# A change to a kernel

A Trainium2 kernel in raw Bass. Each change is traced through the code before it is run; then its result is given, and at the end why.

## The inputs

From the reference program:

~~~python
D_MODEL = 1024
BATCH = 1
SEQ = 256
DEPTH = 2
DEC_BATCH = 1
DEC_SEQ = 1024
PAST_LEN = 512
GRID_W = 64
MLA_HEADS = 4
QK_NOPE = 128
QK_ROPE = 64
V_HEAD = 128
Q_RANK = 256
KV_RANK = 128
MLA_WIDTH = MLA_HEADS * V_HEAD
CONV_GROUPS = 4
CONV_WIDTH = 256
CONV_K = 3
CMLP_GROUPS = 4
CMLP_WIDTH = 256
CHUNK = 128
MIX_WIDTH = MLA_WIDTH + CONV_WIDTH + CMLP_WIDTH
IN_WIDTH = Q_RANK + KV_RANK + QK_ROPE + 3 * CONV_WIDTH + 2 * CMLP_WIDTH
N_EXPERTS = 16
EC_FACTOR = 2
EXPERT_FF = D_MODEL // 2
ROPE_BASE = 10000.0
EPS = 1e-6
Q_BLOCK = 128
kernel_name = "hybrid_mla_conv_gmlp_ec_diffusion_step"
_drawn_inputs = setup_inputs
def setup_inputs(seed: int = 0) -> dict:
    key = jax.random.key(seed)
    ks = jax.random.split(key, 26)
    f32 = jnp.float32
    def nrm(k, shape, scale):
        return jax.random.normal(k, shape, f32) * scale
    return {
        "x_prompt": nrm(ks[0], (BATCH, SEQ, D_MODEL), 1.0),
        "x_sample": nrm(ks[1], (DEC_BATCH, DEC_SEQ, D_MODEL), 1.0),
        "cache_ckv": nrm(ks[2], (DEC_BATCH, DEPTH, PAST_LEN, KV_RANK), 1.0),
        "cache_krope": nrm(ks[3], (DEC_BATCH, DEPTH, PAST_LEN, QK_ROPE), 1.0),
        "c": nrm(ks[4], (DEC_BATCH, D_MODEL), 1.0),
        "c_ctx": nrm(ks[5], (D_MODEL,), 1.0),
        "w_ada": nrm(ks[6], (DEPTH, D_MODEL, 6 * D_MODEL), 0.5 * D_MODEL ** -0.5),
        "b_ada": nrm(ks[7], (DEPTH, 6 * D_MODEL), 0.02),
        "norm1_g": 1.0 + nrm(ks[8], (DEPTH, D_MODEL), 0.05),
        "norm2_g": 1.0 + nrm(ks[9], (DEPTH, D_MODEL), 0.05),
        "w_in": nrm(ks[10], (DEPTH, D_MODEL, IN_WIDTH), D_MODEL ** -0.5),
        "q_norm_g": 1.0 + nrm(ks[11], (DEPTH, Q_RANK), 0.05),
        "kv_norm_g": 1.0 + nrm(ks[12], (DEPTH, KV_RANK), 0.05),
        "w_uq": nrm(ks[13], (DEPTH, Q_RANK, MLA_HEADS * (QK_NOPE + QK_ROPE)), Q_RANK ** -0.5),
        "w_ukv": nrm(ks[14], (DEPTH, KV_RANK, MLA_HEADS * (QK_NOPE + V_HEAD)), KV_RANK ** -0.5),
        "conv_w": nrm(ks[15], (DEPTH, CONV_K, CONV_WIDTH), CONV_K ** -0.5),
        "spatial_w": nrm(ks[16], (DEPTH, CMLP_GROUPS, CHUNK, CHUNK), CHUNK ** -0.5),
        "spatial_b": 1.0 + nrm(ks[17], (DEPTH, CMLP_GROUPS, CHUNK), 0.1),
        "w_out": nrm(ks[18], (DEPTH, MIX_WIDTH, D_MODEL), MIX_WIDTH ** -0.5),
        "w_router": nrm(ks[19], (DEPTH, D_MODEL, N_EXPERTS), D_MODEL ** -0.5),
        "w_gate": nrm(ks[20], (DEPTH, N_EXPERTS, D_MODEL, EXPERT_FF), D_MODEL ** -0.5),
        "w_up": nrm(ks[21], (DEPTH, N_EXPERTS, D_MODEL, EXPERT_FF), D_MODEL ** -0.5),
        "w_down": nrm(ks[22], (DEPTH, N_EXPERTS, EXPERT_FF, D_MODEL), EXPERT_FF ** -0.5),
        "final_norm_g": 1.0 + nrm(ks[23], (D_MODEL,), 0.05),
    }
def setup_inputs(seed=0):
    import zlib
    import numpy as np
    out = dict(_drawn_inputs(seed))
    spreads = {}
    factors = {'cache_ckv': 7.129, 'cache_krope': 8.0, 'norm2_g': 3.54, 'q_norm_g': 8.0}
    for name, (base, spread) in spreads.items():
        noise = np.random.default_rng([zlib.crc32(name.encode()), seed]).standard_normal(out[name].shape)
        drawn = base * np.exp(spread * noise) if base else spread * noise
        out[name] = __import__('jax').numpy.asarray(drawn.astype(out[name].dtype))
    for name, factor in factors.items():
        out[name] = (out[name] * factor).astype(out[name].dtype)
    return out
~~~

## The kernel

This version passes the check below. Parts that the changes do not touch are left out, as marked.

~~~python
from contextlib import ExitStack
import numpy as np
import concourse.bass as bass
from concourse import mybir
F32 = mybir.dt.float32
U32 = mybir.dt.uint32
ALU = mybir.AluOpType
ACT = mybir.ActivationFunctionType
AX = mybir.AxisListType.X
P = 128
DEPTH, D = 2, 1024
NP, NS, PAST = 256, 1024, 512
T = NP + NS
NT = T // P
PT = NP // P
KD = D // P
HEADS, NOPE, ROPE, VH = 4, 128, 64, 128
QR, KVR = 256, 128
E, FF = 16, 512
CAP_P, CAP_S = 2 * NP // E, 2 * NS // E
SLOTS = CAP_P + CAP_S
# ... lines 22 to 27 left out
CONV_BLOCKS = [("gc0", 2, 0), ("xc0", 2, 256), ("gc1", 2, 128), ("xc1", 2, 384), ("gb0", 3, 0), ("gb1", 3, 128)]
NC = len(CONV_BLOCKS)
# ... lines 30 to 39 left out
def rounds_of(n):
    return 1 if ITEMS[n][1] is PROMPT_TILES else 3
ROUND_AT = [0]
for _n in range(NI):
    ROUND_AT.append(ROUND_AT[-1] + 2 * rounds_of(_n))
ROUNDS = ROUND_AT[-1]
UV_CHUNKS = [(1, 0), (1, 1), (0, 0), (0, 1), (2, 0), (2, 1), (0, 2), (0, 3), (1, 2), (1, 3), (2, 2), (2, 3)]
# ... lines 47 to 52 stand in the diff
    def done(self, ins):
# ... lines 54 to 65 left out
def backbone(nc, x_prompt, x_sample, cache_ckv, cache_krope, c, c_ctx, w_ada, b_ada, norm1_g, norm2_g, w_in,
             q_norm_g, kv_norm_g, w_uq, w_ukv, conv_w, spatial_w, spatial_b, w_out, w_router, w_gate, w_up,
             w_down, final_norm_g, rope_cos, rope_sin, rope_cos_t, rope_sin_t, y_prompt, y_sample, new_ckv, new_krope):
    x_dram = nc.dram_tensor("x_dram", (T, D), F32, kind="Internal").ap()
    xn_dram = nc.dram_tensor("xn_dram", (T, D), F32, kind="Internal").ap()
    mod_dram = nc.dram_tensor("mod_dram", (DEPTH, 2, 6 * D), F32, kind="Internal").ap()
    with ExitStack() as ctx:
        def sb(name, shape, dt=F32):
            return ctx.enter_context(nc.sbuf_tensor(name, shape, dt))
        def sem(name):
            return ctx.enter_context(nc.semaphore(name))
        ring = sb("ring", [P, 3, 4096])
        r1 = sb("r1", [P, 10240])
        lat = sb("lat", [P, 6144])
        r2 = sb("r2", [P, 9216])
        mix = sb("mix", [P, KD, T])
        cos = sb("cos", [P, NS])
# ... lines 83 to 90 stand in the diff
        scale2_all = sb("scale2_all", [P, DEPTH, 2, KD])
        w_r_all = sb("w_r_all", [P, DEPTH, KD, E])
        gkv_all = sb("gkv_all", [P, DEPTH, KVR])
        cos_tok = sb("cos_tok", [P, NT - PT, ROPE])
# ... lines 95 to 117 left out
        c_rows = sb("c_rows", [16, P])
        c_t = sb("c_t", [P, 16])
        PS = ctx.enter_context(nc.psum_tensor("PS", [P, 8, 512], F32))
        def psum(bank, n, rows=P):
# ... lines 122 to 127 stand in the diff
        CKVT = r1[:, 7680:7680 + KEYS].rearrange("p (k c) -> p k c", c=KVR)
# ... lines 129 to 137 stand in the diff
        aff = lat[0:E, 0:T]
        top_v = lat[0:E, 1280:1280 + SLOTS]
        top_f = lat[0:E, 1440:1440 + SLOTS]
        XT = [r2[:, D * i:D * (i + 1)] for i in range(4)]
# ... lines 142 to 163 left out
        XD = [r2[:, D * i:D * (i + 1)] for i in range(2)]
# ... lines 165 to 167 left out
        H2 = [r2[:, D * (7 + i):D * (8 + i)].rearrange("p (k t) -> p k t", k=KD) for i in range(2)]
        XS = r2[:, 0:D]
        XST = [r2[:, 2048 + 1280 * i:3328 + 1280 * i].rearrange("p (k s) -> p k s", k=KD) for i in range(2)]
        SG = r2[:, 4608:5248].rearrange("p (b s) -> p b s", b=4)
# ... lines 172 to 178 stand in the diff
                for u, (_, w) in enumerate(W_IN_UNITS)]
        W_UQN = ring[:, 1, 0:1024].rearrange("p (k n) -> p k n", k=2)
        W_UQR = ring[:, 1, 1024:1536].rearrange("p (k n) -> p k n", k=2)
        W_UKV = ring[:, 1, 1536:2560]
# ... lines 183 to 186 left out
        W_D = ring[:, 2, :].rearrange("p (k n) -> p k n", k=4)
        consts_landed = sem("consts_landed")
        ident_zero = sem("ident_zero")
        ident_ready = sem("ident_ready")
# ... lines 191 to 200 stand in the diff
        vec_ready = sem("vec_ready")
        xt_landed = [sem(f"xt_landed{i}") for i in range(4)]
# ... lines 203 to 223 left out
        conv_summed = sem("conv_summed")
# ... lines 225 to 247 left out
        pt_ready = sem("pt_ready")
# ... lines 249 to 255 left out
        xd_landed = [sem(f"xd_landed{i}") for i in range(2)]
# ... lines 257 to 294 left out
        ye_added = sem("ye_added")
# ... lines 296 to 305 left out
        def at(layer, per_layer, n):
            return layer * per_layer + n
        x_tiles = x_dram.rearrange("(t p) d -> t p d", p=P)
# ... lines 309 to 316 stand in the diff
        w_g_src = w_gate.rearrange("l e (k p) n -> l e p k n", p=P)
        w_u_src = w_up.rearrange("l e (k p) n -> l e p k n", p=P)
# ... lines 319 to 337 stand in the diff
            for l in range(DEPTH):
                sp.wait_ge(gate_summed, l * E + 1)
                unit(0, (W_IN[0], w_in_src[l, :, :, 0:448]))
# ... lines 341 to 347 stand in the diff
                for k in range(2):
# ... lines 349 to 357 stand in the diff
                    sp.wait_ge(gate_summed, l * E + e + 1)
                    unit(0, (W_G, w_g_src[l, e]))
                    sp.wait_ge(up_summed, l * E + e + 1)
                    unit(1, (W_U, w_u_src[l, e]))
                    sp.wait_ge(down_summed, l * E + e + 1)
# ... lines 363 to 368 stand in the diff
                               pattern=[[-1, P]], channel_multiplier=1).then_inc(ident_ready, 1)
# ... lines 370 to 402 stand in the diff
                                         (raw_kr[:, :, ROPE:P], cache_krope[0, l].rearrange("(t p) d -> p t d", p=P))):
                            pool.dma_start(dst, src).then_inc(cache_landed, 16)
                        pool.dma_start(SPW, spatial_w[l].rearrange("g p q -> p g q")).then_inc(sp_landed, 16)
                pool.wait_ge(latnorm_ready, at(l, NT, PT))
# ... lines 407 to 412 stand in the diff
                        .then_inc(g_landed, 16)
                pool.dma_start(g2s, mod_dram[l, 1:2, 5 * D:6 * D].to_broadcast([P, D])).then_inc(g_landed, 16)
                for j in range(4):
                    pool.dma_start(g2p[32 * j:32 * j + 32, :],
                                   mod_dram[l, 0:1, 5 * D + 256 * j:5 * D + 256 * (j + 1)].to_broadcast([32, 256]))\
                        .then_inc(g_landed, 16)
# ... lines 419 to 425 stand in the diff
                for t in range(NT):
                    pool.wait_ge(xo_ready, at(l, NT, t + 1))
                    pool.dma_start(x_tiles[t], XO[t % 2]).then_inc(xo_stored[t % 2], 16)
# ... lines 429 to 454 left out
                with pool.Fori(0, E // 2) as ee:
                    for par in range(2):
# ... lines 457 to 468 left out
                        pool.indirect_dma_start(x_quarters, bass.IndirectOffsetOnAxis(scol[:, 1:2], 0), YEP, None,
                                                compute_op=ALU.add).then_inc(ye_added, 16)
                        pool.wait_ge(ys_ready, l * E + e + 2)
                        stand_alone()
                        pool.indirect_dma_start(x_dram, bass.IndirectOffsetOnAxis(scol[:, 0:1], 0), YES, None,
                                                compute_op=ALU.add).then_inc(ye_added, 16)
                pool.wait_ge(ye_added, l * (32 * E) + 32 * E + 32)
# ... lines 476 to 479 left out
            pool.dma_start(g1[:, 0, :], final_norm_g[None, :].to_broadcast([P, D])).then_inc(fg_landed, 16)
            for t in range(2):
                pool.dma_start(XD[t % 2], x_tiles[t]).then_inc(fx_landed[t % 2], 16)
            for t in range(NT):
                pool.wait_ge(fy_ready, t + 1)
                dst = y_prompt[0, t * P:(t + 1) * P, :] if t < PT else y_sample[0, (t - PT) * P:(t - PT + 1) * P, :]
                pool.dma_start(dst, XO[t % 2]).then_inc(fy_stored[t % 2], 16)
                if t + 2 < NT:
                    pool.dma_start(XD[t % 2], x_tiles[t + 2]).then_inc(fx_landed[t % 2], 16)
            for s in range(2):
                pool.wait_ge(fy_stored[s], 16 * NT // 2)
            pool.wait_ge(ctx_stored, 32 * DEPTH)
        @block.tensor
        def _(pe):
            for signal in (gate_summed, up_summed, down_summed):
                pe.sem_inc(signal, 1)
            pe.wait_ge(ident_ready, 4)
# ... lines 497 to 519 stand in the diff
                    pe.wait_ge(xn_ready, at(l, NT, t + 1))
                    if t >= 2:
# ... lines 522 to 527 left out
                def turn_latents(t):
                    pe.wait_ge(latnorm_ready, at(l, NT, t + 1))
                    if t >= 2:
                        pe.wait_ge(lt_copied, at(l, NT, t - 1))
                    ckv = CKVP[:, t, :] if t < PT else CKVL[t % 2]
# ... lines 533 to 539 stand in the diff
                    if t + 1 < NT:
# ... lines 541 to 586 left out
                for b, (name, u, c0) in enumerate(CONV_BLOCKS):
# ... lines 588 to 601 left out
                    if b < 4:
                        for m in (2 * b, 2 * b + 1):
# ... lines 604 to 607 left out
                            g, half = m // 2, m % 2
# ... lines 609 to 611 left out
                    else:
                        for r in ((0, 1) if b == 4 else (2, 3, 4)):
# ... lines 614 to 622 left out
                            if r >= 2:
# ... lines 624 to 626 left out
                                for j in range(4):
                                    m = 4 * (r - 2) + j
                                    src = W_UQN[:, m % 2, (m // 2) * P:(m // 2 + 1) * P] if m < 8 else \
# ... lines 630 to 686 left out
                def rotary_scores(n, c):
# ... lines 688 to 690 left out
                    for slot in range(2):
                        rows = slice(ROPE * slot, ROPE * (slot + 1))
                        ins = pe.matmul(psum(3 * slot + c, w), QP[rows, ITEMS[n][0], q], KR[rows, keys],
# ... lines 694 to 699 stand in the diff
                    k = turned(n, slot, r)
                    pe.wait_ge(exp_done, at(l, 2 * NI, 2 * n + slot + 1))
                    if k > 1:
# ... lines 703 to 708 stand in the diff
                    ins.then_inc(p_turned, 1)
                def times_values(n, slot, r):
                    if n < 0 or r >= rounds_of(n):
                        return
                    p, t = ITEMS[n]
                    pe.wait_ge(pt_ready, at(l, ROUNDS, turned(n, slot, r)))
# ... lines 715 to 726 left out
                def turn_out(n):
# ... lines 728 to 732 left out
                    pe.wait_ge(pt_ready, at(l, ROUNDS, done))
# ... lines 734 to 738 left out
                def value_heads(m):
# ... lines 740 to 743 left out
                    pe.matmul(psum(m % 6, tn), W_UKV[:, h * 256 + NOPE:(h + 1) * 256], mix[:, h, t0:t0 + tn],
                              start=True, stop=True).then_inc(uvh_summed, 1)
# ... lines 746 to 751 stand in the diff
                    scores(n, 0, 0)
# ... lines 753 to 770 left out
                    turn(n - 1, 1, 2)
# ... lines 772 to 778 stand in the diff
                value_heads(0)
# ... lines 780 to 871 left out
                with pe.Fori(0, E // 2) as ee:
                    for par in range(2):
# ... lines 874 to 904 left out
                        for n in range(2):
                            for k in range(4):
                                ins = pe.matmul(psum(4 + n, 512), HID[:, k, 0:CAP_S], W_D[:, k, n * 512:(n + 1) * 512],
                                                start=(k == 0), stop=(k == 3))
                        ins.then_inc(down_summed, 1)
        @block.scalar
# ... lines 911 to 922 stand in the diff
                mod_t, vec_t = mod_all[:, l, :], vec_all[:, l, :]
                scale1, scale2 = scale1_all[:, l, :, :], scale2_all[:, l, :, :]
                def root_mean_square(dst, src, scratch, t):
                    own.done(act.activation(scratch, src, ACT.Square, accum_out=ss_act[:, t:t + 1]))
                    return act.activation(dst, ss_act[:, t:t + 1], ACT.Sqrt, bias=eps[:, :], scale=1.0 / D)
                def x_stats(t):
                    uses = (3, 3, 2, 2)[t % 4]
                    act.wait_ge(xt_landed[t % 4], at(l, 16 * uses, 16 * (t // 4 + 1)))
                    root_mean_square(ss[:, t:t + 1], XT[t % 4], junk, t).then_inc(ss_ready, 1)
                def modulate_x(t):
                    g = 0 if t < PT else 1
                    act.wait_ge(h_turned, at(l, NT, t + 1))
                    for k in range(KD // 2):
                        ins = act.activation(hT[:, k, t * P:(t + 1) * P], PS[:, 2 * (t % 2), k * P:(k + 1) * P],
                                             ACT.Identity, bias=mod_t[:, g * 48 + k:g * 48 + k + 1],
                                             scale=scale1[:, g, k:k + 1])
# ... lines 939 to 945 stand in the diff
                        x_stats(t + 2)
# ... lines 947 to 951 left out
                    own.done(act.activation(junk_kv, PS[:, 4 + t % 2, QR:QR + KVR], ACT.Square,
                                            scale=float(KVR) ** -0.5, accum_out=ss_lat[:, t, 1:2]))
                    act.activation(rms_lat[:, t, :], ss_lat[:, t, :], ACT.Sqrt, bias=eps[:, :])\
                        .then_inc(latstat_ready, 1)
                for t in range(NT):
                    act.wait_ge(uv_summed, at(l, NT, t + 1))
                    act.activation(UV[:, t, :], psum(t % 4, 512), ACT.Copy).then_inc(uv_copied, 1)
                    if t == 2:
                        act.wait_ge(sp_turned, at(l, 1, 1))
                        act.activation(WST, psum(6, 512), ACT.Copy).then_inc(sp_ready, 1)
                    if t == 3:
                        act.wait_ge(cache_turned, at(l, 1, 1))
                        act.activation(CKV[:, NP:NP + PAST], psum(7, 512), ACT.Copy).then_inc(cache_ready, 1)
# ... lines 965 to 971 left out
                for b in (0, 2):
                    act.wait_ge(conv_summed, at(l, NC, b + 1))
                    act.activation(Y[b // 2], psum_wide(0, T), ACT.Copy).then_inc(gc_copied, 1)
# ... lines 975 to 1032 left out
                copy_out(NI - 2)
                for m in (2, 4, 6, 8):
# ... lines 1035 to 1040 stand in the diff
                        root_mean_square(ss[:, s:s + 1], XO[s % 2], junk_d, s).then_inc(ss2_ready, 1)
                    t = s - 1
                    if 0 <= t < NT:
# ... lines 1044 to 1047 left out
                        for k in range(KD // 2):
                            ins = act.activation(H2[t % 2][:, k, :], PS[:, 4 + k // 4, (k % 4) * P:(k % 4 + 1) * P],
                                                 ACT.Identity, bias=mod_t[:, g * 48 + 24 + k:g * 48 + 25 + k],
                                                 scale=scale2[:, g, k:k + 1])
# ... lines 1052 to 1060 left out
                    if 0 <= t < NT:
                        act.wait_ge(aff_turned, at(l, NT, t + 1))
                        act.activation(aff[:, t * P:(t + 1) * P], psum(7, P, E), ACT.Copy).then_inc(afft_ready, 1)
# ... lines 1064 to 1077 left out
                with act.Fori(0, E // 2) as ee:
                    for par in range(2):
                        e = ee * 2 + par
                        act.wait_ge(gate_summed, l * E + e + 2)
                        for b in range(2):
                            src = PS[:, b, :].rearrange("p (b s) -> p b s", b=2)[:, :, 0:SLOTS]
# ... lines 1084 to 1092 left out
        def _(dve):
            own = Steps(dve, dve_own)
            dve.sem_inc(ys_ready, 1)
            dve.sem_inc(yp_ready, 1)
            for j in range(4):
# ... lines 1098 to 1116 stand in the diff
                def normalise_x(t):
                    dve.wait_ge(ss_ready, at(l, NT, t + 1))
                    step(dve.reciprocal(rstd[:, t:t + 1], ss[:, t:t + 1]))
                    dve.tensor_scalar(XT[t % 4], XT[t % 4], rstd[:, t:t + 1], None, ALU.mult).then_inc(xn_ready, 1)
# ... lines 1121 to 1128 left out
                def copy_latents(t):
                    dve.wait_ge(lt_turned, at(l, NT, t + 1))
                    c0 = t * P if t < PT else t * P + PAST
                    for k in range(2):
# ... lines 1133 to 1138 stand in the diff
                for t in range(NT):
# ... lines 1140 to 1151 left out
                    dve.tensor_copy(KPE[:, t, :], PS[:, 4 + t % 2, QR + KVR:448]).then_inc(latnorm_ready, 1)
# ... lines 1153 to 1166 left out
                dve.tensor_copy(KPD[:, :, ROPE:P], KPE[:, 0:PT, :]).then_inc(rope_ready, 1)
                def spatial(m):
                    g, half = m // 2, m % 2
# ... lines 1170 to 1177 left out
                for cg in range(2):
# ... lines 1179 to 1181 left out
                    dve.wait_ge(conv_summed, at(l, NC, 2 * cg + 2))
                    dve.tensor_tensor(z, y, psum_wide(3, T), ALU.mult).then_inc(xc_used, 1)
# ... lines 1184 to 1198 left out
                for cg in range(2):
                    dve.wait_ge(conv_summed, at(l, NC, 5 + cg))
                    dve.tensor_tensor(mix[:, 4 + cg, :], Y[cg], psum_wide(3 * cg, T), ALU.mult).then_inc(gb_used, 1)
                def rotate(p):
                    x = QP[:, p, NP:T]
                    dve.wait_ge(qp_copied, at(l, 2, p + 1))
                    step(dve.stream_shuffle(SHUF, x, [(i + 16) % 32 for i in range(32)]))
# ... lines 1206 to 1211 stand in the diff
                dve.wait_ge(qp_ready, at(l, 2, 1))
                rotate(1)
                def row_max(n, slot):
# ... lines 1215 to 1225 left out
                    dve.tensor_scalar(nmax[:, c:c + m], pmax[:, c:c + m], -SCALE, None, ALU.mult).then_inc(max_ready, 1)
                def copy_turned(n, slot, r):
                    if n < 0 or r >= rounds_of(n):
                        return
                    dve.wait_ge(p_turned, at(l, ROUNDS, turned(n, slot, r)))
                    if n:
                        dve.wait_ge(o_summed, at(l, 2 * NI, 2 * (n - 1) + slot + 1))
                    dve.tensor_copy(PTr[slot][:, 4 * r:4 * r + 4, :], psum(6, 512).rearrange("p (k q) -> p k q", q=P))\
                        .then_inc(pt_ready, 1)
# ... lines 1235 to 1252 left out
                def copy_value_heads(m):
                    c, h = UV_CHUNKS[m]
# ... lines 1255 to 1260 stand in the diff
                    invert_sum(n - 1, 0)
# ... lines 1262 to 1264 left out
                    row_max(n, 0)
# ... lines 1266 to 1272 stand in the diff
                copy_turned(n, 0, 1)
# ... lines 1274 to 1287 left out
                for s in range(NT + 3):
                    if s < NT:
                        g = 0 if s < PT else 1
                        dve.wait_ge(out_summed, at(l, NT, s + 1))
                        dve.wait_ge(xd_landed[s % 2], at(l, 16 * NT // 2, 16 * (s // 2 + 1)))
# ... lines 1293 to 1296 left out
                        dve.tensor_tensor(XO[s % 2], XO[s % 2], XD[s % 2], ALU.add).then_inc(xo_ready, 1)
# ... lines 1298 to 1302 left out
                        dve.tensor_scalar(XN[s % 2], XO[s % 2], rstd[:, s:s + 1], None, ALU.mult).then_inc(xn2_ready, 1)
# ... lines 1304 to 1352 left out
                with dve.Fori(0, E // 2) as ee:
                    for par in range(2):
                        e = ee * 2 + par
                        dve.wait_ge(silu_ready, l * E + e + 1)
                        for b in range(2):
# ... lines 1358 to 1361 left out
                            src = PS[:, 2 + b, :].rearrange("p (b s) -> p b s", b=2)[:, :, 0:SLOTS]
# ... lines 1363 to 1405 left out
~~~

## The check

Each version is built for the chip and then run in the instruction-level simulator with its race detector on. The run must end, and the outputs must be finite and agree with the reference within bounds. A version can fail by a data race, a semaphore race, a deadlock, NaN or inf, wrong values, a read of memory that it has not written, or a refusal by the build. The simulator fills memory that was never written with NaN and refuses most reads of bytes that still belong to an earlier tile.

## Change 1, to the kernel above

~~~diff
--- before.py
+++ after.py
@@ -47,6 +47,10 @@
 NU = len(UV_CHUNKS)
 def turned(n, slot, r):
     return ROUND_AT[n] + slot * rounds_of(n) + r + 1
+ADA_FIRST = 4
+ADA_ITEMS = [[(0, n) for n in range(4, 12)] + [(1, n) for n in range(4)], [(1, n) for n in range(4, 12)]]
+ADA_GATES = (4, 5, 10, 11)
+ADA_AT = [0, len(ADA_ITEMS[0]), len(ADA_ITEMS[0]) + len(ADA_ITEMS[1])]
 class Steps:
     def __init__(self, eng, sem):
         self.eng, self.sem, self.n = eng, sem, 0
@@ -83,8 +87,7 @@
         sin = sb("sin", [P, NS])
         ident = sb("ident", [P, P])
         ones = sb("ones", [P, P])
-        mod_rows = sb("mod_rows", [96, P])
-        vec_rows = sb("vec_rows", [29, P])
+        vec_rows = sb("vec_rows", [29, DEPTH, P])
         mod_all = sb("mod_all", [P, DEPTH, 96])
         vec_all = sb("vec_all", [P, DEPTH, 29])
         scale1_all = sb("scale1_all", [P, DEPTH, 2, KD])
@@ -122,6 +125,7 @@
             return PS[0:rows, bank, 0:n]
         def psum_wide(bank, n, rows=P):
             return PS[0:rows, :, :].rearrange("p b n -> p (b n)")[:, bank * 512:bank * 512 + n]
+        mix_flat = mix[:, :, :].rearrange("p k t -> p (k t)")
         hT = r1[:, 0:KD * T].rearrange("p (k t) -> p k t", k=KD)
         QA = r1[:, 0:HEADS * T].rearrange("p (h t) -> p h t", h=HEADS)
         QP = r1[:, 5120:5120 + 2 * T].rearrange("p (h t) -> p h t", h=2)
@@ -129,9 +133,15 @@
         g1 = r1[:, 0:2048].rearrange("p (g d) -> p g d", g=2)
         g2s = r1[:, 2048:3072]
         g2p = r1[:, 3072:3328]
-        ada_w = [r1[:, 4096 * i:4096 * (i + 1)].rearrange("p (k n) -> p k n", k=KD) for i in range(2)]
-        ada_b = [r2[0:1, 512 * i:512 * (i + 1)] for i in range(2)]
-        ada_o = r2[0:2, 1024:1024 + 6 * D]
+        ada_w0 = [r1[:, 0:4096], r1[:, 4096:8192], ring[:, 2, :], mix_flat[:, 5120:9216]]
+        ada_w0 = [w.rearrange("p (k n) -> p k n", k=KD) for w in ada_w0]
+        ada_b0 = mix_flat[:, 9216:9728]
+        ada_s0 = mix_flat[:, 9728:10240]
+        cond0 = r1[:, 8192:8448].rearrange("p (k c) -> p k c", k=KD)
+        ada_w = [ring[:, slot, :].rearrange("p (k n) -> p k n", k=KD) for slot in (2, 0)]
+        cond = r1[:, 9472:9728].rearrange("p (k c) -> p k c", k=KD)
+        ada_b = [r1[:, 9728 + P * i:9728 + P * (i + 1)] for i in range(2)]
+        ada_s = [r1[:, 9984 + P * i:9984 + P * (i + 1)] for i in range(2)]
         CQ = lat[:, 0:2560].rearrange("p (k t) -> p k t", k=2)
         CKV = lat[:, 2560:2560 + KEYS]
         KR = lat[:, 4352:4352 + KEYS]
@@ -172,7 +182,6 @@
         HID = r2[:, 5248:5888].rearrange("p (b s) -> p b s", b=4)
         YES = r2[:, 6144:7168]
         YEP = r2[:, 7168:7424]
-        mix_flat = mix[:, :, :].rearrange("p k t -> p (k t)")
         XSP = mix_flat[:, 0:KD * 544].rearrange("p (k s) -> p k s", k=KD)
         XQ = [mix_flat[:, 4352 + D * q:4352 + D * (q + 1)] for q in range(4)]
         W_IN = [ring[:, LANDED[f"in{u}"][0], 0:KD * w].rearrange("p (k n) -> p k n", k=KD)
@@ -191,10 +200,19 @@
         c_landed = sem("c_landed")
         c_turned = sem("c_turned")
         c_ready = sem("c_ready")
+        ada0_landed = [sem(f"ada0_landed{i}") for i in range(ADA_FIRST)]
+        ada0_summed = sem("ada0_summed")
+        ada0_biased = sem("ada0_biased")
+        ada0_turned = sem("ada0_turned")
         ada_landed = [sem(f"ada_landed{i}") for i in range(2)]
+        ada_zeroed = sem("ada_zeroed")
+        cond_ready = sem("cond_ready")
         ada_summed = sem("ada_summed")
+        ada_biased = sem("ada_biased")
+        ada_turned = sem("ada_turned")
         ada_copied = sem("ada_copied")
         ada_stored = sem("ada_stored")
+        mod_ready = sem("mod_ready")
         landed = [sem(f"unit_landed{i}") for i in range(3)]
         vec_landed = sem("vec_landed")
         vec_turned = sem("vec_turned")
@@ -309,8 +327,8 @@
         xn_tiles = xn_dram.rearrange("(t p) d -> t p d", p=P)
         x_quarters = x_dram.rearrange("t (j c) -> (t j) c", j=4)
         ada_src = w_ada.rearrange("l (k p) (n f) -> l n p k f", p=P, f=512)
-        ada_bsrc = b_ada.rearrange("l (n f) -> l n f", f=512)
-        mod_dst = mod_dram.rearrange("l g (n f) -> l n g f", f=512)
+        ada_bsrc = b_ada.rearrange("l (n j c) -> l j n c", j=4, c=P)
+        mod_dst = mod_dram.rearrange("l g (n j c) -> l g n j c", j=4, c=P)
         w_in_src = w_in.rearrange("l (k p) n -> l p k n", p=P)
         w_uq_src = w_uq.rearrange("l (k p) (h n) -> l p k h n", p=P, h=HEADS)
         w_out_src = w_out.rearrange("l (k p) (h n) -> l h p k n", p=P, h=2)
@@ -319,19 +337,26 @@
         w_d_src = w_down.rearrange("l e (k p) n -> l e p k n", p=P)
         @block.sync
         def _(sp):
-            for half in (slice(0, ROPE), slice(ROPE, P)):
-                sp.dma_start(cos[half, :], rope_cos_t).then_inc(consts_landed, 16)
-                sp.dma_start(sin[half, :], rope_sin_t).then_inc(consts_landed, 16)
+            sp.dma_start(c_rows[0:8, :], c_ctx.rearrange("(k p) -> k p", p=P)).then_inc(c_landed, 16)
+            sp.dma_start(c_rows[8:16, :], c.rearrange("b (k p) -> (b k) p", p=P)).then_inc(c_landed, 16)
+            for n in range(ADA_FIRST):
+                sp.dma_start(ada_w0[n], ada_src[0, n]).then_inc(ada0_landed[n], 16)
+            sp.wait_ge(ada_zeroed, 1)
+            for j in range(4):
+                sp.dma_start(ada_b0[32 * j:32 * j + 2, :].rearrange("p (n c) -> p n c", n=4),
+                             ada_bsrc[0, j:j + 1, 0:4, :].to_broadcast([2, 4, P])).then_inc(ada0_landed[0], 16)
+            for l in range(DEPTH):
+                for dst, src in ((vec_rows[0:8, l, :], norm1_g[l].rearrange("(k p) -> k p", p=P)),
+                                 (vec_rows[8:16, l, :], norm2_g[l].rearrange("(k p) -> k p", p=P)),
+                                 (vec_rows[16:18, l, :], q_norm_g[l].rearrange("(k p) -> k p", p=P)),
+                                 (vec_rows[18:19, l, :], kv_norm_g[l].rearrange("(k p) -> k p", p=P)),
+                                 (vec_rows[19:25, l, :], conv_w[l].rearrange("w (k p) -> (w k) p", p=P)),
+                                 (vec_rows[25:29, l, :], spatial_b[l]),
+                                 (gkv_all[:, l, :], kv_norm_g[l][None, :].to_broadcast([P, KVR])),
+                                 (w_r_all[:, l, :, :], w_router[l].rearrange("(k p) e -> p k e", p=P))):
+                    sp.dma_start(dst, src).then_inc(vec_landed, 16)
             sp.dma_start(cos_tok[:, :, :], rope_cos.rearrange("(t p) d -> p t d", p=P)).then_inc(consts_landed, 16)
             sp.dma_start(sin_tok[:, :, :], rope_sin.rearrange("(t p) d -> p t d", p=P)).then_inc(consts_landed, 16)
-            sp.dma_start(c_rows[0:8, :], c_ctx.rearrange("(k p) -> k p", p=P)).then_inc(c_landed, 16)
-            sp.dma_start(c_rows[8:16, :], c.rearrange("b (k p) -> (b k) p", p=P)).then_inc(c_landed, 16)
-            for n in range(12 * DEPTH):
-                l, s = n // 12, n % 2
-                if n >= 2:
-                    sp.wait_ge(ada_summed, n - 1)
-                sp.dma_start(ada_w[s], ada_src[l, n % 12]).then_inc(ada_landed[s], 16)
-                sp.dma_start(ada_b[s], ada_bsrc[l, n % 12:n % 12 + 1, :]).then_inc(ada_landed[s], 16)
             def unit(slot, *pairs):
                 for dst, src in pairs:
                     sp.dma_start(dst, src).then_inc(landed[slot], 16)
@@ -341,7 +366,13 @@
                 sp.wait_ge(up_summed, l * E + 1)
                 unit(1, (W_IN[1], w_in_src[l, :, :, 1216:1728]))
                 sp.wait_ge(down_summed, l * E + 1)
+                if l == 0:
+                    sp.wait_ge(ada0_summed, ADA_FIRST)
                 unit(2, (W_IN[2], w_in_src[l, :, :, 704:1216]))
+                if l == 0:
+                    for half in (slice(0, ROPE), slice(ROPE, P)):
+                        sp.dma_start(cos[half, :], rope_cos_t).then_inc(consts_landed, 16)
+                        sp.dma_start(sin[half, :], rope_sin_t).then_inc(consts_landed, 16)
                 sp.wait_ge(lat_summed, at(l, NT, NT))
                 unit(0, (W_IN[3], w_in_src[l, :, :, 448:704]))
                 sp.wait_ge(uv_summed, at(l, NT, NT))
@@ -349,9 +380,18 @@
                     unit(1, (W_UQN[:, k, :].rearrange("p (h n) -> p h n", h=HEADS), w_uq_src[l, :, k, :, 0:NOPE]),
                          (W_UQR[:, k, :].rearrange("p (h n) -> p h n", h=HEADS), w_uq_src[l, :, k, :, NOPE:NOPE + ROPE]))
                 unit(1, (W_UKV, w_ukv[l]))
-                sp.wait_ge(conv_summed, at(l, NC, 4))
+                sp.wait_ge(conv_summed, at(l, NC, NC))
+                sp.wait_ge(ada_zeroed, l + 2)
+                for i, (la, n) in enumerate(ADA_ITEMS[l]):
+                    if i >= 2:
+                        sp.wait_ge(ada_biased, ADA_AT[l] + i - 1)
+                    sp.dma_start(ada_w[i % 2], ada_src[la, n]).then_inc(ada_landed[i % 2], 16)
+                    for j in range(4):
+                        sp.dma_start(ada_b[i % 2][32 * j:32 * j + 2, :], ada_bsrc[la, j, n:n + 1, :].to_broadcast([2, P]))\
+                            .then_inc(ada_landed[i % 2], 16)
+                sp.wait_ge(ada_summed, ADA_AT[l + 1] - 1)
                 unit(2, (W_OUT[0], w_out_src[l, 0]))
-                sp.wait_ge(conv_summed, at(l, NC, NC))
+                sp.wait_ge(ada_summed, ADA_AT[l + 1])
                 unit(0, (W_OUT[1], w_out_src[l, 1]))
                 sp.wait_ge(out_summed, at(l, NT, NT))
                 with sp.Fori(0, E) as e:
@@ -363,6 +403,7 @@
                     unit(2, (W_D, w_d_src[l, e]))
         @block.gpsimd
         def _(pool):
+            pool.memset(ada_b0, 0.0).then_inc(ada_zeroed, 1)
             pool.memset(ident[:, :], 0.0).then_inc(ident_zero, 1)
             pool.wait_ge(ident_zero, 1)
             pool.affine_select(out=ident[:, :], in_=ident[:, :], compare_op=ALU.not_equal, fill=1.0, base=0,
@@ -370,33 +411,19 @@
             pool.memset(ones[:, :], 1.0).then_inc(ident_ready, 1)
             pool.memset(eps[:, :], EPS).then_inc(ident_ready, 1)
             pool.memset(idx_s[:, :], 0).then_inc(ident_ready, 1)
-            pool.dma_start(x_dram[0:NP, :], x_prompt[0]).then_inc(ye_added, 16)
-            pool.dma_start(x_dram[NP:T, :], x_sample[0]).then_inc(ye_added, 16)
+            pool.sem_inc(ye_added, 32)
+            def x_tile(l, t):
+                if l:
+                    return x_tiles[t]
+                return x_prompt[0, t * P:(t + 1) * P, :] if t < PT else x_sample[0, (t - PT) * P:(t - PT + 1) * P, :]
             def stand_alone():
                 pool.sem_inc(pool_waited, 1)
-            for l in range(DEPTH):
-                pool.wait_ge(ada_copied, 12 * (l + 1))
-                pool.dma_start(mod_dram[l], ada_o).then_inc(ada_stored, 16)
-            pool.wait_ge(ada_stored, 16 * DEPTH)
-            for l in range(DEPTH):
-                if l:
-                    pool.wait_ge(vec_turned, 2 * l)
-                for dst, src in ((mod_rows[:, :], mod_dram[l].rearrange("g (v p) -> (g v) p", p=P)),
-                                 (vec_rows[0:8, :], norm1_g[l].rearrange("(k p) -> k p", p=P)),
-                                 (vec_rows[8:16, :], norm2_g[l].rearrange("(k p) -> k p", p=P)),
-                                 (vec_rows[16:18, :], q_norm_g[l].rearrange("(k p) -> k p", p=P)),
-                                 (vec_rows[18:19, :], kv_norm_g[l].rearrange("(k p) -> k p", p=P)),
-                                 (vec_rows[19:25, :], conv_w[l].rearrange("w (k p) -> (w k) p", p=P)),
-                                 (vec_rows[25:29, :], spatial_b[l]),
-                                 (gkv_all[:, l, :], kv_norm_g[l][None, :].to_broadcast([P, KVR])),
-                                 (w_r_all[:, l, :, :], w_router[l].rearrange("(k p) e -> p k e", p=P))):
-                    pool.dma_start(dst, src).then_inc(vec_landed, 16)
             for l in range(DEPTH):
                 pool.wait_ge(ye_added, at(l, 32 * E, 32))
                 for t in range(NT):
                     if t >= 4:
                         pool.wait_ge(h_turned, at(l, NT, t - 3))
-                    pool.dma_start(XT[t % 4], x_tiles[t]).then_inc(xt_landed[t % 4], 16)
+                    pool.dma_start(XT[t % 4], x_tile(l, t)).then_inc(xt_landed[t % 4], 16)
                     if t == 3:
                         for dst, src in ((raw_ckv, cache_ckv[0, l].rearrange("(t p) d -> p t d", p=P)),
                                          (raw_kr[:, :, 0:ROPE], cache_krope[0, l].rearrange("(t p) d -> p t d", p=P)),
@@ -407,6 +434,17 @@
                 pool.dma_start(new_ckv[0, l].rearrange("(t p) d -> p t d", p=P), CKVP).then_inc(ctx_stored, 16)
                 pool.dma_start(new_krope[0, l].rearrange("(t p) d -> p t d", p=P), KPE[:, 0:PT, :])\
                     .then_inc(ctx_stored, 16)
+                pool.wait_ge(conv_summed, at(l, NC, NC))
+                pool.memset(ada_b[0], 0.0)
+                pool.memset(ada_b[1], 0.0).then_inc(ada_zeroed, 1)
+                for i, (la, n) in enumerate(ADA_ITEMS[l]):
+                    if n in ADA_GATES:
+                        pool.wait_ge(ada_biased, ADA_AT[l] + i + 1)
+                        for g in range(2):
+                            for j in range(4):
+                                pool.dma_start(mod_dst[la, g, n, j:j + 1, :], ada_s[i % 2][32 * j + g:32 * j + g + 1, :])\
+                                    .then_inc(ada_stored, 16)
+                pool.wait_ge(ada_stored, 512 * (l + 1))
                 pool.wait_ge(summed[1], at(l, NI, NI))
                 for g in range(2):
                     pool.dma_start(g1[:, g, :], mod_dram[l, g:g + 1, 2 * D:3 * D].to_broadcast([P, D]))\
@@ -419,7 +457,7 @@
                 def load_xd(t):
                     if t >= 2:
                         pool.wait_ge(xo_ready, at(l, NT, t - 1))
-                    pool.dma_start(XD[t % 2], x_tiles[t]).then_inc(xd_landed[t % 2], 16)
+                    pool.dma_start(XD[t % 2], x_tile(l, t)).then_inc(xd_landed[t % 2], 16)
                 pool.wait_ge(p_turned, at(l, ROUNDS, ROUNDS))
                 load_xd(0)
                 load_xd(1)
@@ -497,23 +535,25 @@
             pe.wait_ge(c_landed, 32)
             pe.transpose(psum(7, 16), c_rows[:, :], ident[0:16, 0:16]).then_inc(c_turned, 1)
             pe.wait_ge(c_ready, 1)
-            for n in range(12 * DEPTH):
-                s = n % 2
-                if n >= 2:
-                    pe.wait_ge(ada_copied, n - 1)
-                pe.wait_ge(ada_landed[s], 32 * (n // 2 + 1))
+            pe.wait_ge(vec_landed, 128 * DEPTH)
+            for l in range(DEPTH):
+                ins = pe.transpose(PS[:, 6, 32 * l:32 * l + 29], vec_rows[:, l, :], ident[0:29, 0:29])
+            ins.then_inc(vec_turned, 1)
+            pe.wait_ge(cond_ready, 1)
+            for n in range(ADA_FIRST):
+                pe.wait_ge(ada0_landed[n], 80 if n == 0 else 16)
                 for k in range(KD):
-                    pe.matmul(psum(s, 512, 2), c_t[:, k:16:KD], ada_w[s][:, k, :], start=(k == 0), stop=False)
-                pe.matmul(psum(s, 512, 2), ones[0:1, 0:2], ada_b[s], start=False, stop=True).then_inc(ada_summed, 1)
+                    for j in range(4):
+                        ins = pe.matmul(PS[32 * j:32 * j + 32, 5, P * n:P * (n + 1)], cond0[:, k, :],
+                                        ada_w0[n][:, k, P * j:P * (j + 1)], start=(k == 0), stop=(k == KD - 1))
+                ins.then_inc(ada0_summed, 1)
+            pe.wait_ge(ada0_biased, 1)
+            for n in range(ADA_FIRST):
+                ins = pe.transpose(PS[:, 4, P * n:P * (n + 1)], ada_s0[:, P * n:P * (n + 1)], ident[:, :])
+            ins.then_inc(ada0_turned, 1)
             def unit_landed(l, name):
                 slot, n = LANDED[name]
                 pe.wait_ge(landed[slot], l * (16 * SLOT_DMAS[slot]) + 16 * n)
-            for l in range(DEPTH):
-                pe.wait_ge(vec_landed, at(l, 144, 144))
-                if l:
-                    pe.wait_ge(vec_ready, l)
-                pe.transpose(psum(6, 96), mod_rows[:, :], ident[0:96, 0:96]).then_inc(vec_turned, 1)
-                pe.transpose(psum(7, 29), vec_rows[:, :], ident[0:29, 0:29]).then_inc(vec_turned, 1)
             for l in range(DEPTH):
                 w_r = w_r_all[:, l, :, :]
                 def turn_x(t):
@@ -533,7 +573,7 @@
                     for k in range(2):
                         pe.transpose(PS[:, 6 + t % 2, k * P:(k + 1) * P], CQT[t % 2][:, k * P:(k + 1) * P], ident[:, :])
                     pe.transpose(PS[:, 6 + t % 2, 2 * P:3 * P], ckv, ident[:, :]).then_inc(lt_turned, 1)
-                pe.wait_ge(vec_ready, DEPTH)
+                pe.wait_ge(mod_ready, 2 * l + 1)
                 turn_x(0)
                 unit_landed(l, "in0")
                 for t in range(NT):
@@ -694,6 +734,21 @@
                                         start=(slot == 1), stop=(slot == 0))
                     if c == parts_of(n) - 1:
                         ins.then_inc(summed[0], 1)
+                def modulation(i):
+                    if i < 0 or i >= len(ADA_ITEMS[l]):
+                        return
+                    pe.wait_ge(ada_landed[i % 2], 80 * ((ADA_AT[l] + i) // 2 + 1))
+                    pe.wait_ge(pt_ready, at(l, ROUNDS, turned(i, 1, rounds_of(i) - 1)))
+                    for k in range(KD):
+                        for j in range(4):
+                            ins = pe.matmul(PS[32 * j:32 * j + 32, 6, 0:P], cond[:, k, :],
+                                            ada_w[i % 2][:, k, P * j:P * (j + 1)], start=(k == 0), stop=(k == KD - 1))
+                    ins.then_inc(ada_summed, 1)
+                def turn_modulation(i):
+                    if i < 0 or i >= len(ADA_ITEMS[l]):
+                        return
+                    pe.wait_ge(ada_biased, ADA_AT[l] + i + 1)
+                    pe.transpose(PS[:, 6, 0:P], ada_s[i % 2], ident[:, :]).then_inc(ada_turned, 1)
                 def turn(n, slot, r):
                     if n < 0 or r >= rounds_of(n):
                         return
@@ -703,6 +758,8 @@
                         pe.wait_ge(pt_ready, at(l, ROUNDS, k - 1))
                     if n and slot == 1 and r == 0:
                         pe.wait_ge(o_copied, at(l, NI, n))
+                    if slot == 0 and r == 0 and 0 < n <= len(ADA_ITEMS[l]):
+                        pe.wait_ge(ada_copied, ADA_AT[l] + n)
                     for j in range(4):
                         ins = pe.transpose(PS[:, 6, j * P:(j + 1) * P], Pr[slot][:, (4 * r + j) * P:(4 * r + j + 1) * P],
                                            ident[:, :])
@@ -746,6 +803,7 @@
                 pe.wait_ge(qa_ready, at(l, HEADS, HEADS))
                 pe.wait_ge(ct_ready, at(l, 2, 2))
                 pe.wait_ge(qp_ready, at(l, 2, 2))
+                pe.wait_ge(cond_ready, l + 2)
                 for n in range(NI):
                     if n:
                         pe.wait_ge(exp_done, at(l, 2 * NI, 2 * n - 1))
@@ -772,7 +830,9 @@
                     scores(n, 1, 1)
                     scores(n, 1, 2)
                     times_values(n - 1, 1, 1)
+                    modulation(n - 1)
                     times_values(n - 1, 1, 2)
+                    turn_modulation(n - 1)
                 n = NI - 1
                 pe.wait_ge(o_copied, at(l, NI, NI - 2))
                 pe.wait_ge(exp_done, at(l, 2 * NI, 2 * n + 1))
@@ -911,12 +971,6 @@
         def _(act):
             act.wait_ge(c_turned, 1)
             act.activation(c_t[:, :], psum(7, 16), ACT.Silu).then_inc(c_ready, 1)
-            for n in range(12 * DEPTH):
-                act.wait_ge(ada_summed, n + 1)
-                if n == 12:
-                    act.wait_ge(ada_stored, 16)
-                act.activation(ada_o[:, 512 * (n % 12):512 * (n % 12 + 1)], psum(n % 2, 512, 2), ACT.Copy)\
-                    .then_inc(ada_copied, 1)
             own = Steps(act, act_own)
             act.wait_ge(ident_ready, 4)
             for l in range(DEPTH):
@@ -939,7 +993,7 @@
                     ins.then_inc(h_ready, 1)
                 x_stats(0)
                 x_stats(1)
-                act.wait_ge(vec_ready, DEPTH)
+                act.wait_ge(mod_ready, 2 * l + 1)
                 modulate_x(0)
                 for t in range(NT):
                     if t + 2 < NT:
@@ -1035,6 +1089,7 @@
                     copy_value_heads(m)
                 copy_out(NI - 1)
                 copy_value_heads(10)
+                act.wait_ge(mod_ready, 2 * l + 2)
                 for s in range(NT + 3):
                     if s < NT:
                         act.wait_ge(xo_ready, at(l, NT, s + 1))
@@ -1098,19 +1153,33 @@
                 own.done(dve.memset(jcol[32 * j:32 * j + 32, :], float(j)))
             def step(ins):
                 own.done(ins)
-            for l in range(DEPTH):
-                dve.wait_ge(vec_turned, 2 * l + 2)
-                step(dve.tensor_copy(mod_all[:, l, :], psum(6, 96)))
-                step(dve.tensor_copy(vec_all[:, l, :], psum(7, 29)))
+            def first_scale(l):
                 for g in range(2):
-                    for scale, v, gain in ((scale1_all, 1, 0), (scale2_all, 4, 8)):
-                        ins = dve.scalar_tensor_tensor(out=scale[:, l, g, :],
-                                                       in0=mod_all[:, l, g * 48 + v * 8:g * 48 + v * 8 + 8], scalar=1.0,
-                                                       in1=vec_all[:, l, gain:gain + 8], op0=ALU.add, op1=ALU.mult)
-                ins.then_inc(vec_ready, 1)
-            dve.wait_ge(vec_ready, DEPTH)
-            dve.wait_ge(vec_landed, 144 * DEPTH)
-            dve.wait_ge(consts_landed, 96)
+                    ins = dve.scalar_tensor_tensor(out=scale1_all[:, l, g, :], in0=mod_all[:, l, g * 48 + 8:g * 48 + 16],
+                                                   scalar=1.0, in1=vec_all[:, l, 0:8], op0=ALU.add, op1=ALU.mult)
+                ins.then_inc(mod_ready, 1)
+            def second_scale(l):
+                for g in range(2):
+                    ins = dve.scalar_tensor_tensor(out=scale2_all[:, l, g, :], in0=mod_all[:, l, g * 48 + 32:g * 48 + 40],
+                                                   scalar=1.0, in1=vec_all[:, l, 8:16], op0=ALU.add, op1=ALU.mult)
+                ins.then_inc(mod_ready, 1)
+            def condition(dst):
+                step(dve.memset(dst, 0.0))
+                dve.tensor_copy(dst[:, :, 0:2], c_t.rearrange("p (g k) -> p k g", g=2)).then_inc(cond_ready, 1)
+            dve.wait_ge(c_ready, 1)
+            condition(cond0)
+            dve.wait_ge(vec_turned, 1)
+            step(dve.tensor_copy(vec_all[:, :, :], PS[:, 6, 0:64].rearrange("p (l v) -> p l v", l=2)[:, :, 0:29]))
+            dve.wait_ge(ada0_summed, ADA_FIRST)
+            dve.tensor_tensor(ada_s0, psum(5, 512), ada_b0, ALU.add).then_inc(ada0_biased, 1)
+            dve.wait_ge(ada0_turned, 1)
+            for g in range(2):
+                ins = dve.tensor_copy(mod_all[:, 0, g * 48:g * 48 + 16],
+                                      psum(4, 512).rearrange("p (v r) -> p v r", r=32)[:, :, g])
+            step(ins)
+            first_scale(0)
+            dve.wait_ge(mod_ready, 1)
+            dve.wait_ge(vec_landed, 128 * DEPTH)
             for l in range(DEPTH):
                 mod_t, vec_t = mod_all[:, l, :], vec_all[:, l, :]
                 scale1, scale2 = scale1_all[:, l, :, :], scale2_all[:, l, :, :]
@@ -1133,6 +1202,8 @@
                         dve.tensor_scalar(CQ[:, k, t * P:(t + 1) * P], PS[:, 6 + t % 2, k * P:(k + 1) * P],
                                           vec_t[:, 16 + k:17 + k], None, ALU.mult)
                     dve.tensor_copy(CKV[:, c0:c0 + P], PS[:, 6 + t % 2, 2 * P:3 * P]).then_inc(lt_copied, 1)
+                if l == 0:
+                    dve.wait_ge(consts_landed, 96)
                 normalise_x(0)
                 normalise_x(1)
                 modulate_x(0)
@@ -1206,6 +1277,7 @@
                     step(dve.tensor_tensor(SHUF, SHUF, sin[:, :], ALU.mult))
                     step(dve.tensor_tensor(x, x, cos[:, :], ALU.mult))
                     dve.tensor_tensor(x, x, SHUF, ALU.add).then_inc(qp_ready, 1)
+                condition(cond)
                 dve.wait_ge(wa_summed, at(l, 1, 1))
                 dve.tensor_copy(W_A.rearrange("p h k c -> p (h k c)"), psum_wide(0, 1024)).then_inc(wa_ready, 1)
                 rotate(0)
@@ -1255,6 +1327,32 @@
                     t0, tn = CHUNKS[c]
                     dve.wait_ge(uvh_summed, at(l, NU, m + 1))
                     dve.tensor_copy(mix[:, h, t0:t0 + tn], psum(m % 6, tn)).then_inc(uvh_copied[1], 1)
+                def bias_modulation(i):
+                    if i < 0 or i >= len(ADA_ITEMS[l]):
+                        return
+                    stored = [ADA_AT[m] + k for m in range(DEPTH) for k, (_, n) in enumerate(ADA_ITEMS[m])
+                              if n in ADA_GATES and ADA_AT[m] + k <= ADA_AT[l] + i - 2]
+                    if stored:
+                        dve.wait_ge(ada_stored, 128 * len(stored))
+                    dve.wait_ge(ada_summed, ADA_AT[l] + i + 1)
+                    if i >= 2:
+                        dve.wait_ge(ada_turned, ADA_AT[l] + i - 1)
+                    dve.tensor_tensor(ada_s[i % 2], psum(6, P), ada_b[i % 2], ALU.add).then_inc(ada_biased, 1)
+                def copy_modulation(i):
+                    if i < 0 or i >= len(ADA_ITEMS[l]):
+                        return
+                    la, n = ADA_ITEMS[l][i]
+                    dve.wait_ge(ada_turned, ADA_AT[l] + i + 1)
+                    for g in range(2):
+                        ins = dve.tensor_copy(mod_all[:, la, g * 48 + 4 * n:g * 48 + 4 * n + 4],
+                                              psum(6, P).rearrange("p (v r) -> p v r", r=32)[:, :, g])
+                    ins.then_inc(ada_copied, 1)
+                    if n in (3, 9):
+                        dve.wait_ge(ada_copied, ADA_AT[l] + i + 1)
+                    if n == 3:
+                        first_scale(la)
+                    if n == 9:
+                        second_scale(la)
                 for n in range(NI):
                     for r in range(3):
                         copy_turned(n - 1, 0, r)
@@ -1266,7 +1364,9 @@
                     copy_turned(n - 1, 1, 2)
                     invert_sum(n - 1, 1)
                     row_max(n, 1)
+                    bias_modulation(n - 1)
                     scale_out(n - 1, 1)
+                    copy_modulation(n - 1)
                 n = NI - 1
                 copy_turned(n, 0, 0)
                 copy_value_heads(1)
~~~

### Trace

1. Hunks in order.
 - Constants: `ADA_FIRST`, `ADA_ITEMS` (12 items in layer 0, 8 in layer 1), `ADA_GATES`, `ADA_AT = [0, 12, 20]`.
 - Buffers: `mod_rows` goes and `vec_rows` gains a layer axis. `ada_w0`, `ada_b0`, `ada_s0`, `cond0` are laid over r1, ring slot 2 and mix; `ada_w`, `cond`, `ada_b`, `ada_s` over ring slots 2 and 0 and r1 from 9472.
 - New semaphores: `ada0_*`, `ada_zeroed`, `cond_ready`, `ada_biased`, `ada_turned`, `mod_ready`.
 - SP: startup loads reordered; modulation loads before `W_OUT`.
 - Pool: no copy of x into `x_dram`; `x_tile`; zeroing of `ada_b`; gate stores on `ada_stored`.
 - PE: startup matmuls in banks 4, 5, 6; `modulation` and `turn_modulation` in bank 6.
 - ACT: old modulation loop removed; waits on `mod_ready`.
 - DVE: `condition`, the scale functions, `bias_modulation`, `copy_modulation`.

2. Startup memory. mix holds 8*1280 = 10240 columns, so `ada_w0[3]` at 5120:9216, `ada_b0` at 9216:9728 and `ada_s0` at 9728:10240 fit and are disjoint. `cond0` at r1 8192:8448 is above the two r1 weights. `ada_b0` is zeroed on all partitions, SP waits `ada_zeroed` 1, then writes two rows per quadrant. PE waits 80 on `ada0_landed[0]`: 16 for weights plus 4*16 for bias, its whole total. DVE reads `ada_b0` after `ada0_summed` 4, so behind that wait. `cond0` is memset through `step`, filled, and PE waits `cond_ready` 1.

3. Startup arithmetic. Each j writes 32 rows of bank 5, a separate quadrant. Does the start flag of n=1 hurt n=0? The Trainium skill's PSUM page says it clears bits and not data, over the bank and written quadrants; n=0 is already complete, so no. After the transpose, column 128n+32j+g holds chunk 4n+j of row g, which `(v r)` with r=32 selects. Values agree with `mod_all`'s old layout.

4. Could hT overwrite startup data? hT writers wait `mod_ready` 1, which follows `ada0_turned`. Ring slot 2 is reloaded only after `ada0_summed` 4. `vec_landed` totals 8*16*2 = 256 = 128*DEPTH; `consts_landed` totals 6*16 = 96. Both waits take the full total. Removing the x copy is covered: layer 0 reads the inputs directly through `x_tile` and `sem_inc(ye_added, 32)` supplies the old base.

5. Attention-phase memory. `KR` begins at 4352 = 2560+KEYS, so KEYS is 1792 and `CKVT` ends at 9472, where `cond` starts. These columns also belong to hT, whose last printed readers are the conv blocks. DVE passes `conv_summed` 6 before `condition(cond)`; Pool and SP wait for NC explicitly. `ada_w` slots 2 and 0 held in-units 2 and 3, both used by then. `W_OUT[0]` waits `ADA_AT[l+1]-1` = 11: item 10, the last in ring slot 2. `W_OUT[1]` waits 12: item 11, ring slot 0. Layer 1 gives 19 and 20 likewise.

6. Loads. Each item adds 16+64 = 80 to `ada_landed[i % 2]`. Items 0, 2 and 10 of slot 0 need 80, 160, 480. Item i+2 is issued only after item i is biased, which follows PE's wait on item i, so no later load can contribute early. Layer 1 starts at 12, an even base, so parity holds.

7. Bank 6. In trip n, `modulation(n-1)` waits `pt_ready` for the last round of item n-1, so DVE has emptied the bank. DVE biases after `ada_summed`; PE transposes after `ada_biased`; DVE copies after `ada_turned`; `turn(n,0,0)` waits `ada_copied` n, which includes item n-1. No PE write meets a DVE read on the printed lines. The full item list and the position of `turn_out` are left out.

8. Is there a cycle? DVE reaches `row_max(n,1)`, which needs `scores(n,1,2)`; PE issues those before `modulation(n-1)`. DVE then biases, releasing `turn_modulation`; `scale_out(n-1,1)` needs `times_values(n-1,1,2)`, which PE issues before `turn_modulation`. Of the items, SP's loads wait only on earlier ones and Pool's stores on their own, and DVE waits only for the stores of earlier items. No cycle is seen. `mod_ready` runs 1 (first, layer 0), 2 (n=9), 3 (layer 1, n=3), 4, matching waits 2l+1 and 2l+2. DVE's own later reads of the scales are reached through PE's and ACT's waits.

9. Gate stores. Pool does, per gate item, `pool.wait_ge(ada_biased, ADA_AT[l] + i + 1)` and then 8 DMAs from `ada_s[i % 2]`, each `.then_inc(ada_stored, 16)`: 128 per item on one semaphore. Gate items have global indices 0, 1, 6, 7, 12, 13, 18, 19. Question: can DVE's wait before reusing `ada_s` be met by the wrong stores?
 - i=0, 1: nothing to wait for.
 - i=2: `stored` = [0], so DVE waits `ada_stored` 128, then overwrites `ada_s[0]`. `bias_modulation(1)` has already raised `ada_biased` to 2 in the previous trip. Pool has no wait between item 0's stores and item 1's other than `ada_biased` 2, so item 1's 8 stores may be in flight too, from `ada_s[1]`, on the same semaphore.
 - Up to 256 increments are then possible while DVE needs 128 from item 0 alone. Seven stores of item 0 plus one of item 1 also reach 128, as do mixtures of single engine increments.

10. Does anything restore order? All stores leave the Pool queue. The Trainium skill's DMA page says completion is not FIFO per issuing engine, and that with two in-flight DMAs on one semaphore the count can be filled by the later one; it asks for one semaphore per in-flight slot. The other DVE waits, `ada_summed` 3 and `ada_turned` 1, come from PE and say nothing about the stores. So the read of `ada_s[0]` by item 0's DMA is not ordered before DVE's write for item 2.
 The kernel's other streams avoid this by slot: `xt_landed[t % 4]`, `xo_stored[t % 2]`, `fy_stored[t % 2]`, `ada_landed[i % 2]`.

11. Other trips. i=3 waits 256 and only items 0 and 1 can have been issued, since item 6 needs `ada_biased` 7: exact. i=8 waits 384 while item 7's stores may be in flight: the same fault. Layer 1 repeats it at local i=2, waiting 640 with item 13 in flight. Pool's own waits of 512 and 1024 take full totals and are sound.

12. Remaining operand check: `c_t.rearrange("p (g k) -> p k g", g=2)` acts on the tensor name without a slice; whether the handle offers that is not shown by the other printed lines, which slice first. A small build risk remains, as does an instruction-order model that keeps same-queue DMAs ordered.

13. Weighing. Startup, banks, counts and the wait cycle close. The open fault is `ada_stored`: at i=2 of layer 0, a wait for 128 can be met by increments from two items' stores. The ambiguous wait exists in the code itself, and the possible overwrite of `ada_s[0]` follows from it. The forecast is a semaphore race reported on that wait, ahead of any data race on the buffer.

Verdict before the run: it fails with a semaphore race (chance of passing: 23 in 100).

### Result

The version failed with a semaphore race.

~~~text
SemaphoreRace: DVE (I-9251) waits for semaphore $121 ada_stored >= 128, which can be met by Pool (I-324) (incremented it to 16), Pool (I-325) (incremented it to 32), Pool (I-326) (incremented it to 48), Pool (I-327) (incremented it to 64), Pool (I-328) (incremented it to 80), Pool (I-329) (incremented it to 96), Pool (I-330) (incremented it to 112), Pool (I-331) (incremented it to 128) and also by Pool (I-333) (incremented it to 144), Pool (I-334) (incremented it to 160), Pool (I-335) (incremented it to 176), Pool (I-336) (incremented it to 192), Pool (I-337) (incremented it to 208), Pool (I-338) (incremented it to 224), Pool (I-339) (incremented it to 240), Pool (I-340) (incremented it to 256): on hardware the wait may pass after either.
~~~

## Trying a fix

Steps 9 to 11 found it. Pool I-324 to I-331 are item 0's eight stores, I-333 to I-340 item 1's; DVE I-9251 is the wait for 128. Pool must finish one gate item's stores before issuing the next, which needs no further semaphore and covers every later gate.

~~~diff
--- before.py
+++ after.py
@@ -445,5 +445,5 @@
                                 pool.dma_start(mod_dst[la, g, n, j:j + 1, :], ada_s[i % 2][32 * j + g:32 * j + g + 1, :])\
                                     .then_inc(ada_stored, 16)
-                pool.wait_ge(ada_stored, 512 * (l + 1))
+                        pool.wait_ge(ada_stored, 512 * l + 128 * (ADA_GATES.index(n) + 1))
                 pool.wait_ge(summed[1], at(l, NI, NI))
                 for g in range(2):
~~~

Pool's waits take 128, 256, 384 and 512, then 640 to 1024, each the whole total issued so far. A later gate's increments are then ordered after those that DVE counted, at items 2, 8 and 14 alike. The last wait of a layer equals the removed one. Pool waits only on its own stores, so no cycle is added. The main risk is a second fault in the interleaved attention phase, whose lines are partly left out. Chance of passing: 76 in 100.

The patched version stopped with an error in the simulator.

~~~text
RuntimeError: Attempt to update semaphore #233 ye_added in software dma but it must start at 0 and instead its value is 32
~~~

### A second try, on top of the first

The first fault is gone, and another that it hid now shows. Semaphore #233 `ye_added` must be 0 when a software DMA first updates it, but finds 32. The change replaced the two x copies, DMAs that each raised it by 16, with `pool.sem_inc(ye_added, 32)`. The next printed updates are the scatter-adds, `pool.indirect_dma_start(...)` with `.then_inc(ye_added, 16)`, so their first one meets the 32. A repair has to let DMAs raise the count. Dropping the base would mean lowering `at(l, 32 * E, 32)` and the wait ending in `32 * E + 32`, and likely others among the left-out lines. Two one-row copies in place of the increment supply the same base from a start of 0, without bringing back the full copy of x.

~~~diff
--- before.py
+++ after.py
@@ -412,5 +412,6 @@
             pool.memset(eps[:, :], EPS).then_inc(ident_ready, 1)
             pool.memset(idx_s[:, :], 0).then_inc(ident_ready, 1)
-            pool.sem_inc(ye_added, 32)
+            pool.dma_start(x_dram[0:1, :], x_prompt[0, 0:1, :]).then_inc(ye_added, 16)
+            pool.dma_start(x_dram[NP:NP + 1, :], x_sample[0, 0:1, :]).then_inc(ye_added, 16)
             def x_tile(l, t):
                 if l:
~~~

The first update of `ye_added` is a DMA's again, from 0, and both increments are in before Pool's first wait for 32, so every later count stands. The two rows are written before Pool passes that wait, and the `XO` stores overwrite them later, so no race on `x_dram` arises. Layer 0 reads the inputs directly. The remaining risk is in what the simulator has not reached: the experts and layer 1, where the modulation buffers are used again. Chance of passing: 85 in 100.

The patched version passed the check.

The run confirms both cures together, in the simulator and not on a chip. Layer 0 still reads x from the inputs, and two one-row copies remain whose data nothing printed reads. Pool's wait orders more than is needed: item 1's stores, which read the other buffer, now follow item 0's. No run tested dropping the base of 32; that left-out lines wait on it was a guess.

## Why change 1 failed

The Trainium skill's DMA page decides the first fault: a DMA's 16 engines finish independently, and each adds its own increment, so a count short of the full total, on a semaphore shared by two groups in flight, does not show which has finished. The original kernel's single `ada_stored` was safe because the second store needed `ada_copied` 24, which ACT raises only after passing `ada_stored` 16. With Pool waiting out each gate item, a later item's increments come after those that DVE counted.

The second fault has its own rule on that page: a DMA's semaphore must be 0 at first DMA use. Before the change the copies of `x_prompt` and `x_sample` were the first updates of `ye_added`, so it held.

By that page a chip could be harmed by the first fault: DVE may overwrite `ada_s[0]` while a store still reads it, giving wrong gates in `mod_dram`. How often is not run.

The trace in hindsight. Steps 9 and 10 decided the first fault. Recounted: i=8 in layer 0 waits 384 for items 0, 1 and 6 with item 7 possibly in flight, and local i=2 in layer 1 waits 5*128 = 640. Step 12's doubt about `c_t.rearrange` is settled, since the version built and ran as far as this wait; so is its doubt about a model that keeps same-queue DMAs ordered. Step 4 had the base of 32 right but took `sem_inc(ye_added, 32)` as a full substitute for the copies, without asking which kind of instruction raises the semaphore first; the second fault lay there. Steps 7 and 8 rested partly on left-out lines, such as the item list and `turn_out`; neither patch edits the bank 6 sequence, and the patched version passed with it.

To carry over. When a change stores from alternating buffers and a writer waits for the older buffer's DMAs, count every increment that can already be issued on that semaphore; if the newer buffer's stores can add to it before all the increments of the older ones are in, the wait does not prove the older ones finished. When a change replaces a DMA by a plain increment, check also that the semaphore is still 0 when a software DMA first updates it.
